# A change to a kernel

A Trainium2 kernel in raw Bass. Each change is traced through the code before it is run; then its result is given, and at the end why.

## The inputs

From the reference program:

~~~python
D_MODEL = 1024
BATCH = 1
SEQ = 128
DEPTH = 2
DEC_BATCH = 1
DEC_SEQ = 1024
PAST_LEN = 128
GRID_W = 64
EPS = 1e-6
CHUNK = 64
Q_BLOCK = 128
MLA_HEADS = 4
Q_LORA = 256
KV_LORA = 128
NOPE_DIM = 64
ROPE_DIM = 32
MLA_V_DIM = 64
ROPE_BASE = 10000.0
MLA_SCALE = (NOPE_DIM + ROPE_DIM) ** -0.5
GLA_HEADS = 4
GLA_DK = 64
GLA_DV = 64
GLA_GATE_RANK = 16
GLA_TAU = 16.0
GDN_HEADS = 8
GDN_DK = 64
GDN_DV = 64
CONV_W = 3
N_EXPERTS = 16
EXPERT_FF = 1024
EC_CAPACITY = 2
MLA_W = MLA_HEADS * MLA_V_DIM
GLA_QK = GLA_HEADS * GLA_DK
GLA_W = GLA_HEADS * GLA_DV
GDN_QK = GDN_HEADS * GDN_DK
GDN_W = GDN_HEADS * GDN_DV
MIX_W = MLA_W + GLA_W + GDN_W
IN_SIZES = (Q_LORA, KV_LORA, ROPE_DIM,
            GLA_QK, GLA_QK, GLA_W, 2 * GLA_GATE_RANK, GLA_W,
            GDN_QK, GDN_QK, GDN_W, GDN_W, 2 * GDN_HEADS, 2 * GDN_HEADS)
IN_DIM = sum(IN_SIZES)
kernel_name = 'hybrid_mla_gla_gdn_ec_flow_step'
~~~

The reference program's inputs, by name, type and shape:

~~~text
x_prompt: float32 [1, 128, 1024]
x_sample: float32 [1, 1024, 1024]
cache_ckv: float32 [1, 2, 128, 128]
cache_krope: float32 [1, 2, 128, 32]
state_gla: float32 [1, 2, 2, 4, 64, 64]
state_gdn: float32 [1, 2, 2, 8, 64, 64]
c: float32 [1, 1024]
c_ctx: float32 [1024]
w_in: float32 [2, 1024, 3552]
mla_q_norm: float32 [2, 256]
mla_wq_b: float32 [2, 256, 384]
mla_kv_norm: float32 [2, 128]
mla_wkv_b: float32 [2, 128, 512]
gla_wg: float32 [2, 2, 16, 256]
gla_bg: float32 [2, 2, 256]
gla_out_norm: float32 [2, 64]
gdn_conv: float32 [2, 3, 1536]
gdn_a_log: float32 [2, 2, 8]
gdn_dt_bias: float32 [2, 2, 8]
gdn_out_norm: float32 [2, 64]
w_out: float32 [2, 1024, 1024]
w_mod: float32 [2, 1024, 6144]
b_mod: float32 [2, 6144]
sandwich_norms: float32 [2, 4, 1024]
w_router: float32 [2, 1024, 16]
w_e1: float32 [2, 16, 1024, 1024]
w_e3: float32 [2, 16, 1024, 1024]
w_e2: float32 [2, 16, 1024, 1024]
~~~

## The kernel

This version passes the check below. Parts that the changes do not touch are left out, as marked.

~~~python
from contextlib import ExitStack, contextmanager
import numpy as np
import concourse.bass as bass
from concourse import mybir
F32 = mybir.dt.float32
I32 = mybir.dt.int32
U32 = mybir.dt.uint32
ALU = mybir.AluOpType
ACT = mybir.ActivationFunctionType
AX = mybir.AxisListType
P = 128
D = 1024
KD = D // P
DEPTH = 2
SEQ = 128
DEC = 1024
PAST = 128
ROWS = SEQ + DEC
TILES = ROWS // P
# ... lines 20 to 30 left out
GQ = H_GLA * GK
# ... lines 32 to 36 left out
E_N = 16
FF = 1024
KF = FF // P
CAP_S = 2 * DEC // E_N
CAP_P = 2 * SEQ // E_N
CAP = CAP_S + CAP_P
# ... lines 43 to 55 left out
class Stage:
# ... lines 57 to 59 left out
    def sb(self, name, shape, dt=F32):
        return self.ctx.enter_context(self.nc.sbuf_tensor(f"{self.name}_{name}_{self.layer}", shape, dt))
    def ps(self, name, shape, dt=F32):
        return self.ctx.enter_context(self.nc.psum_tensor(f"{self.name}_{name}_{self.layer}", shape, dt))
    def sem(self, name):
        s = self.ctx.enter_context(self.nc.semaphore(f"{self.name}_{name}_{self.layer}"))
        self.sems.append(s)
        if not name.endswith("_steps"):
            self.shared(len(self.sems)).sem_inc(s, 1)
        return s
# ... lines 70 to 77 left out
        st = Stage(nc, name, ctx, layer)
# ... lines 79 to 109 left out
WIDE = 4 * 512
# ... lines 111 to 121 left out
def front(nc, T, B, l):
# ... lines 123 to 145 left out
    with stage(nc, "front", l) as st:
# ... lines 147 to 166 left out
        acc, macc = st.ps("acc", [P, 2, 512]), st.ps("macc", [P, 512])
        tr = st.ps("tr", [P, 5, 512])
# ... lines 169 to 172 left out
        gate = flat(keysT)[:, 3 * D:5 * D].rearrange("p (c d) -> p c d", c=2)
        ygain = flat(out)[:, 0:D]
        taps = xflat.rearrange("p (s j t c) -> p s j t c", s=2, j=3, t=3)
        xhat = flat(keysT)[:, 0:3 * D].rearrange("p (s d) -> p s d", s=3)
        sq = flat(values)[:, 0:2 * D].rearrange("p (s d) -> p s d", s=2)
        ksq = flat(out)[:, D:D + 4 * KVL].rearrange("p (t c) -> p t c", t=4)
        turned = tr[:, 0:4, :].rearrange("p (s b) (k c) -> p s (b k) c", s=2, c=P)
# ... lines 180 to 189 left out
        w_in, w_used = ([st.sem(f"{x}{s}") for s in range(2)] for x in ("w_in", "w_used"))
# ... lines 191 to 199 left out
        mixed, conv_done, sq_done, hss_done, hrs_done, y_done = (st.sem(x) for x in (
# ... lines 201 to 208 left out
        with st.block() as block:
            @block.sync
            def _(sp):
# ... lines 212 to 228 left out
                def store_mod(n):
                    sp.wait_ge(row_done, 4 * (n - own_rows) + 5)
                    for q in range(4):
                        c = n * WIDE + q * 512
                        dst = T["mod"][:, c:c + 512] if n < 3 else T["mod_next"][:, q * 512:(q + 1) * 512]
# ... lines 234 to 241 left out
                def load_wide(i):
# ... lines 243 to 245 left out
                    if n < 3:
                        src = wmod[:, k, n * WIDE:(n + 1) * WIDE]
                    else:
                        src = T["w_mod"][l + 1].rearrange("(k p) n -> p k n", p=P)[:, k, 0:WIDE]
# ... lines 250 to 274 left out
                def store_conv(i):
# ... lines 276 to 280 left out
                    dst = T["qkv"][3 * g * P:(3 * g + 3) * P, p * 512:(p + 1) * 512].rearrange("(t p) c -> p t c", p=P)
# ... lines 282 to 813 left out
CH = 64
GROUPS = 5
KEYS_W = 10 * P
def scan(nc, T, B, l):
    H, G, PR = H_GDN, H_GLA, H_GDN // 2
    chunks = [2, 4, 4, 4, 4]
    first = [0, 2, 6, 10, 14]
# ... lines 821 to 838 left out
    with stage(nc, "scan", l) as st:
# ... lines 840 to 853 left out
        RD = st.sb("RD", [P, 2, 4, 2, PR])
        eg = st.sb("eg", [P, 2, 3, 32])
        S = st.sb("S", [P, 2, 2, PR, GK])
# ... lines 857 to 888 left out
        ident, cumB, strB, m64, dsel = B.ident, B.masks[:, 2, :], B.masks[:, 3, :], B.half_mask, B.dsel
# ... lines 890 to 906 left out
        half = lambda i: slice(i * CH, (i + 1) * CH)
        quad = lambda i: slice(i * 32, (i + 1) * 32)
        before, after = [quad(0), quad(3)], [quad(1), quad(2)]
# ... lines 910 to 913 left out
        with st.block() as block:
            @block.sync
            def _(sp):
                def rows(name, d, at, n, c0, c1):
# ... lines 918 to 920 left out
                    src = T[name][r:r + n, c0:c1].rearrange("(m t) c -> t m c", t=CH)
                    return src[:, ::-1, :] if d else src
                def load_gates(g):
# ... lines 924 to 926 left out
                    for d in range(2):
                        dst = lambda x: x[half(d), g % 2, 0:chunks[g] * H].rearrange("p (m h) -> p m h", h=H)
# ... lines 929 to 937 left out
                def load_v(g):
                    if g > 1:
                        sp.wait_ge(av_p, first[g - 1] + 1)
                    for d in range(2):
                        dst = v[half(d), g % 2, 0:chunks[g]].rearrange("p m h e -> p m (h e)")
# ... lines 943 to 949 left out
                def store_gdn(g, m):
                    c = first[g] + m
                    sp.wait_ge(o_v, c + 2)
                    for d in range(2):
                        dst = rows("scan_b" if d else "scan_f", d, c * CH, CH, GQ, 768)
                        sp.dma_start(dst[:, 0, :], od[half(d), c % 2].rearrange("p h e -> p (h e)")).then_inc(od_out[c % 2], 16)
                def store_gla(h):
                    sp.wait_ge(sg_v, 2 * h + 3)
                    for d in range(2):
                        dst = rows("scan_b" if d else "scan_f", d, h * P, P, 0, GQ)
# ... lines 960 to 1385 left out
            def _(act):
# ... lines 1387 to 1392 left out
                def turned(g, i, which, made, done):
# ... lines 1394 to 1456 left out
                def scores(n):
# ... lines 1458 to 1468 left out
                    if n < UNITS:
                        parts = key_parts(n)
                        for c, (at, size) in enumerate(parts):
                            i = turn["scores", n, c]
                            act.wait_ge(made, i + 2)
                            ins = act.activation(prob[:, n % 2, at:at + size], ring[:, i % 2, 0:size], ACT.Copy)
# ... lines 1475 to 1632 left out
            def _(dve):
                own, step = dsem, Steps()
                def state_gates(g):
                    dve.wait_ge(gate_in[g % 2], 64 * (g // 2) + 65)
                    for d in range(2):
                        src = la[half(d), g % 2, 0:chunks[g] * H].rearrange("p (m r a) -> p a m r", r=PR, a=2)
                        for a in range(2):
                            ins = dve.tensor_copy(RD[half(d), a, 0:chunks[g], d, :], src[:, a])
# ... lines 1641 to 1707 left out
                def gla_state(h, m):
# ... lines 1709 to 1715 left out
                    dve.tensor_tensor(SG[:, n], SG[:, n], pA[:, 0:2, 2 * m * CH:2 * (m + 1) * CH].rearrange("p d (r e) -> p d r e", e=GK), ALU.add).then_inc(own, step())
# ... lines 1717 to 1723 left out
                def first_latents(j):
# ... lines 1725 to 1735 left out
                    cos, sin = (B.rope[:, t, j, :].unsqueeze(1).to_broadcast([P, H_MLA, ROPE // 2]) for j in range(2))
# ... lines 1737 to 1741 left out
                    dve.tensor_tensor(qa[:, s, :, NOPE + 1:QD:2], qtmp[:, 2], qtmp[:, 3], ALU.add).then_inc(own, step())
                    dve.wait_ge(own, step.n)
                    dve.sem_inc(qa_v, 1)
                def attend(i):
# ... lines 1746 to 1749 left out
                    if n < UNITS:
                        w = P if unit(n)[1] == 0 else 9 * P
                        c = slice(n % 2, n % 2 + 1)
                        if n >= 2:
                            dve.wait_ge(exp_a, n)
                        dve.tensor_reduce(top[:, c], prob[:, n % 2, 0:w], AX.X, ALU.max).then_inc(own, step())
                        dve.wait_ge(own, step.n)
                        dve.tensor_scalar(mx[:, c], top[:, c], -MLA_SCALE, None, ALU.mult).then_inc(max_v, 1)
                    if 1 <= n <= UNITS:
                        c = slice((n - 1) % 2, (n - 1) % 2 + 1)
# ... lines 1760 to 1871 left out
def mixer_output(nc, T, B, l):
    W3 = 768
    NH = W3 // GK
    with stage(nc, "mixer", l) as st:
        wout = st.sb("wout", [P, KD, D])
        wr = st.sb("wr", [P, KD, E_N])
        gain = st.sb("gain", [P, 2, GK])
        gate, ygain = st.sb("gate", [P, 2, D]), st.sb("ygain", [P, D])
        o = st.sb("o", [P, 2, D])
# ... lines 1881 to 1883 left out
        oT, xT = st.sb("oT", [P, 2, KD, P]), st.sb("xT", [P, 2, KD, P])
        sq = st.sb("sq", [P, 2, D])
        branch = st.sb("branch", [P, D])
        xhat = st.sb("xhat", [P, 2, D])
        mx, den = st.sb("mx", [P, 2]), st.sb("den", [P, 2])
        ex = st.sb("ex", [P, 2, E_N])
        af = st.sb("af", [P, 2, E_N + 2])
        affT = st.sb("affT", [E_N + 2, ROWS])
        acc, ring = st.ps("acc", [P, 2, D]), st.ps("ring", [P, 2, 4, P])
        lg, at = st.ps("lg", [P, 512]), st.ps("at", [P, 512])
        c_in, w_in, r_in, gate_in = (st.sem(x) for x in ("c_in", "w_in", "r_in", "gate_in"))
# ... lines 1895 to 1904 left out
        with st.block() as block:
            @block.sync
            def _(sp):
                def load(t):
# ... lines 1909 to 1912 left out
                    for dst, src in ((o[:, s, 0:256], T["mla_out"][r:r + P, :]), (o[:, s, 256:], T["scan_f"][r:r + P, :]), (ob[:, s], T["scan_b"][r:r + P, :]),
                                     (z[:, s, 0:GQ], T["proj"][q:q + P, C_GZ:C_DQ]), (z[:, s, GQ:], T["proj"][q:q + P, C_DZ:C_DB])):
                        sp.dma_start(dst, src).then_inc(t_in[s], 16)
                load(0)
                wo = T["w_out"][l].rearrange("(k p) n -> p k n", p=P)
                for k in range(0, KD, 2):
                    sp.dma_start(wout[:, k:k + 2], wo[:, k:k + 2]).then_inc(w_in, 16)
                load(1)
                for c in range(2):
                    sp.dma_start(gate[:, c, :], T["mod"][c, 2 * D:3 * D].partition_broadcast(P)).then_inc(gate_in, 16)
# ... lines 1923 to 1930 left out
                for t in range(0, TILES):
                    if t >= 0:
                        sp.wait_ge(xhat_v, t + 2)
                        sp.dma_start(T["xhat"][t * P:(t + 1) * P, :], xhat[:, t % 2]).then_inc(stored[t % 2], 16)
# ... lines 1935 to 1942 left out
            def _(pool):
                own, step = psem, Steps()
                pool.memset(power[:], -0.5).then_inc(own, step())
                def head_scales(t):
                    if has(t):
                        pool.wait_ge(heads_v, t + 2)
                        r = ss[:, t % 2]
                        pool.tensor_scalar(r, r, GK * EPS, None, ALU.add).then_inc(own, step())
                        pool.wait_ge(own, step.n)
                        pool.tensor_tensor(r, r, power[:], ALU.pow).then_inc(heads_p, 1)
                def row_scale(t, i, done, scaled):
                    if has(t):
                        pool.wait_ge(done, t + 2)
                        r = rs[:, t % 2, i:i + 1]
                        pool.tensor_scalar(r, r, D * EPS, None, ALU.add).then_inc(own, step())
# ... lines 1958 to 1964 left out
            def _(act):
                act.dma_start(gain[:, 0, :], T["gla_out_norm"][l].partition_broadcast(P)).then_inc(c_in, 16)
                act.dma_start(gain[:, 1, :], T["gdn_out_norm"][l].partition_broadcast(P)).then_inc(c_in, 16)
                def branch_square(t):
                    act.wait_ge(y_p, t + 2)
                    act.activation(sq[:, 0], acc[:, t % 2], ACT.Square, accum_out=rs[:, t % 2, 0:1]).then_inc(y_a, 1)
                for t in range(-3, TILES + 2):
# ... lines 1972 to 1979 left out
                    if has(t - 2):
                        act.wait_ge(mx_v, t - 2 + 2)
                        act.activation(ex[:, s], lg[:, 0:E_N], ACT.Exp, bias=mx[:, s:s + 1], accum_out=den[:, s:s + 1]).then_inc(ex_a, 1)
                    if has(t + 3):
                        if t + 3 >= 2:
                            act.wait_ge(y_p, t + 1 + 2)
                        for i in range(2):
                            act.wait_ge(o_p, 2 * (t + 3) + i + 2)
                            act.activation(oT[:, 1 - s, 4 * i:4 * i + 4], ring[:, i], ACT.Copy).then_inc(oT_a, 1)
            @block.tensor
            def _(pe):
                def turn_o(t):
                    pe.wait_ge(o_v, t + 2)
                    for i in range(2):
# ... lines 1994 to 1997 left out
                        for k in range(4):
                            c = (4 * i + k) * P
                            mm = pe.transpose(ring[:, i, k, :], o[:, t % 2, c:c + P], B.ident)
                        mm.then_inc(o_p, 1)
                def turn_x(t):
                    pe.wait_ge(xhat_v, t + 2)
                    for i in range(2):
# ... lines 2005 to 2008 left out
                        for k in range(4):
                            c = (4 * i + k) * P
                            mm = pe.transpose(ring[:, i, k, :], xhat[:, t % 2, c:c + P], B.ident)
                        mm.then_inc(x_p, 1)
                def project(t):
                    pe.wait_ge(oT_a, 2 * t + 3)
                    if t == 0:
                        pe.wait_ge(w_in, 65)
                    if t >= 2:
                        pe.wait_ge(acc_v, t)
                    for n in range(2):
                        for k in range(KD):
                            mm = pe.matmul(acc[:, t % 2, n * 512:(n + 1) * 512], oT[:, t % 2, k, :], wout[:, k, n * 512:(n + 1) * 512], start=k == 0, stop=k == KD - 1)
                    mm.then_inc(y_p, 1)
                def route(t):
# ... lines 2024 to 2027 left out
                    for k in range(KD):
                        mm = pe.matmul(lg[:, 0:E_N], xT[:, t % 2, k, :], wr[:, k, :], start=k == 0, stop=k == KD - 1)
                    mm.then_inc(lg_p, 1)
                def turn_affinity(t):
                    pe.wait_ge(af_v, t + 2)
                    pe.wait_ge(at_v, t + 1)
                    pe.transpose(at[0:E_N + 2, 0:P], af[:, t % 2], B.ident).then_inc(at_p, 1)
# ... lines 2035 to 2048 left out
            def _(dve):
                own, step = dsem, Steps()
                dve.memset(af[:], 0.0).then_inc(own, step())
                def head_sums(t):
# ... lines 2053 to 2055 left out
                    dve.tensor_tensor(m, m, ob[:, s], ALU.add).then_inc(own, step())
# ... lines 2057 to 2059 left out
                    dve.tensor_reduce(ss[:, s], ob[:, s].rearrange("p (h e) -> p h e", e=GK), AX.X, ALU.add).then_inc(heads_v, 1)
                    dve.tensor_tensor(m, m, z[:, s], ALU.mult).then_inc(own, step())
                def head_norms(t):
# ... lines 2063 to 2065 left out
                    dve.tensor_tensor(mh[:, 0:H_GLA], mh[:, 0:H_GLA], gain[:, 0:1, :].to_broadcast([P, H_GLA, GK]), ALU.mult).then_inc(own, step())
                    dve.tensor_tensor(mh[:, H_GLA:], mh[:, H_GLA:], gain[:, 1:2, :].to_broadcast([P, H_GDN, GK]), ALU.mult).then_inc(own, step())
                    dve.wait_ge(own, step.n)
                    dve.wait_ge(heads_p, t + 2)
                    dve.tensor_tensor(mh, mh, ss[:, s].unsqueeze(2).to_broadcast([P, NH, GK]), ALU.mult).then_inc(o_v, 1)
                def modulate(t):
# ... lines 2072 to 2074 left out
                    for i in range(2):
                        dve.wait_ge(x_p, 2 * t + i + 2)
                        for k in range(4 * i, 4 * i + 4):
                            ins = dve.tensor_scalar(xT[:, t % 2, k, :], ring[:, i, k % 4, :], B.scale[:, c, 1, k:k + 1], B.shift[:, c, 1, k:k + 1], ALU.mult, ALU.add)
                        ins.then_inc(xT_v, 1)
                def residual(t):
                    s = t % 2
                    if t == 0:
                        dve.wait_ge(gate_in, 49)
                        for c in range(2):
                            dve.scalar_tensor_tensor(gate[:, c, :], gate[:, c, :], float(D) ** 0.5, ygain[:], ALU.mult, ALU.mult).then_inc(own, step())
# ... lines 2086 to 2091 left out
                    dve.scalar_tensor_tensor(branch[:], acc[:, s], rs[:, s, 0:1], gate[:, 1 if t else 0, :], ALU.mult, ALU.mult).then_inc(acc_v, 1)
                    dve.wait_ge(acc_v, t + 2)
                    dve.tensor_tensor(B.x[:, t, :], B.x[:, t, :], branch[:], ALU.add).then_inc(x_v, 1)
                def normalise(t):
# ... lines 2096 to 2100 left out
                    dve.tensor_scalar(xhat[:, s], B.x[:, t, :], rs[:, s, 1:2], float(D) ** 0.5, ALU.mult, ALU.mult).then_inc(xhat_v, 1)
                def largest(t):
                    s = t % 2
                    dve.wait_ge(lg_p, t + 2)
                    dve.tensor_reduce(mx[:, s:s + 1], lg[:, 0:E_N], AX.X, ALU.max).then_inc(own, step())
                    dve.wait_ge(own, step.n)
                    dve.tensor_scalar(mx[:, s:s + 1], mx[:, s:s + 1], -1.0, None, ALU.mult).then_inc(mx_v, 1)
                def affinity(t):
# ... lines 2109 to 2114 left out
                    dve.tensor_scalar(af[:, s, 0:E_N], ex[:, s], den[:, s:s + 1], None, ALU.mult).then_inc(af_v, 1)
                    dve.wait_ge(af_v, t + 2)
                    dve.tensor_copy(B.aff[:, t, :], af[:, s]).then_inc(own, step())
                for t in range(-3, TILES + 4):
# ... lines 2119 to 2122 left out
                    if t == -3:
                        dve.wait_ge(c_in, 33)
                        dve.tensor_scalar(gain[:], gain[:], float(GK) ** 0.5, None, ALU.mult).then_inc(own, step())
# ... lines 2126 to 2129 left out
                    if has(t + 3):
                        head_norms(t + 3)
                    if has(t - 2):
                        largest(t - 2)
                    if has(t - 2):
                        affinity(t - 2)
                    if has(t - 3):
# ... lines 2137 to 2175 stand in the diff
        with st.block() as block:
            @block.sync
            def _(sp):
# ... lines 2179 to 2192 stand in the diff
                sp.wait_ge(row_in, 16 * (E_N + 2) + 1)
            @block.gpsimd
# ... lines 2195 to 2209 stand in the diff
                gather()
                pool.wait_ge(cleared, 16 * TILES + 1)
                def body(e, s, first):
                    pool.wait_ge(turned, e + 2)
                    pool.wait_ge(idx_done, e + 3)
                    pool.sem_inc(passed, 1)
                    gather()
                    if not first:
                        scatter(e - 1)
                turns(pool, body)
                scatter(E_N - 1)
                pool.wait_ge(gathered, l * ((E_N + 1) * 32) + (E_N + 1) * 32)
            @block.tensor
            def _(pe):
                def turn_x(e):
# ... lines 2225 to 2279 stand in the diff
                            turn_x(e + 1)
# ... lines 2281 to 2291 stand in the diff
                for t in range(TILES):
                    act.dma_start(T["moe"][t * P:(t + 1) * P, :], ye[:]).then_inc(cleared, 16)
                def body(e, s, first):
                    for j in range(KF):
                        act.wait_ge(h_prod, e * KF + j + 2)
# ... lines 2297 to 2313 stand in the diff
                    lo, hi = (0, SEQ) if t == 0 else (SEQ, ROWS)
                    a, b = t * P, (t + 1) * P
                    dve.wait_ge(own, step.n)
                    if a > lo:
                        dve.tensor_scalar(junk[:, 0:a - lo], row[:, lo:a], mine, 0.0, ALU.is_ge, ALU.add, accum_out=counts[:, t, 0:1]).then_inc(own, step())
                    dve.tensor_scalar(junk[:, a - lo:hi - lo], row[:, a:hi], mine, 0.0, ALU.is_gt, ALU.add, accum_out=counts[:, t, 1:2]).then_inc(own, step())
                    dve.wait_ge(own, step.n)
                    dve.scalar_tensor_tensor(junk[:, 0:P], row[:, a:b], mine, later[:], ALU.is_equal, ALU.mult, accum_out=counts[:, t, 2:3]).then_inc(own, step())
                def rank_start(e):
                    dve.wait_ge(row_in, 33)
                    dve.tensor_copy(pair[:, :, 1], B.aff[:, :, e]).then_inc(own, step())
                def rank_end():
                    dve.wait_ge(own, step.n)
                    dve.tensor_reduce(rank[:], counts[:], AX.X, ALU.add).then_inc(own, step())
                    dve.wait_ge(own, step.n)
# ... lines 2329 to 2344 stand in the diff
                def modulate(e, s):
# ... lines 2346 to 2367 stand in the diff
                for t in range(4):
                    rank_tile(t)
                modulate(0, 0)
                for t in range(4, TILES):
                    rank_tile(t)
                rank_end()
                dve.wait_ge(cleared, 16 * TILES + 1)
                dve.wait_ge(own, step.n)
                dve.sem_clear(own)
                step.restart()
                def body(e, s, first):
                    for j in range(KF):
                        b = j % 2
                        dve.wait_ge(silu_done, e * KF + j + 2)
# ... lines 2382 to 2415 stand in the diff
    pool_adds = lambda t: sum(u in by_pool for u in range(t + 1))
    with stage(nc, "last", l) as st:
        y = st.sb("y", [P, TILES, D])
        sq = st.sb("sq", [P, 2, D])
        yss, power = st.sb("yss", [P, TILES]), st.sb("power", [P, 1])
        gate, ygain = st.sb("gate", [P, 2, D]), st.sb("ygain", [P, D])
        gate_in, squared, yrs_l, scaled_v, added_l, added_v, stored = (st.sem(x) for x in (
# ... lines 2423 to 2425 left out
        with st.block() as block:
            @block.sync
            def _(sp):
                sp.dma_start(y[:, 0], T["moe"][0:P, :]).then_inc(moe_in[0], 16)
                for c in range(2):
                    sp.dma_start(gate[:, c, :], T["mod"][c, 5 * D:6 * D].partition_broadcast(P)).then_inc(gate_in, 16)
                sp.dma_start(ygain[:], T["sandwich_norms"][l, 3].partition_broadcast(P)).then_inc(gate_in, 16)
                for t in range(1, TILES):
                    sp.dma_start(y[:, t], T["moe"][t * P:(t + 1) * P, :]).then_inc(moe_in[t], 16)
                for t in range(TILES):
# ... lines 2436 to 2439 left out
                    dst = T["y_sample"][0][(t - 1) * P:t * P, :] if t else T["y_prompt"][0]
                    sp.dma_start(dst, B.x[:, t, :]).then_inc(stored, 16)
# ... lines 2442 to 2450 left out
            def _(pool):
                own, step = psem, Steps()
                pool.memset(power[:], -0.5).then_inc(own, step())
                for t in range(TILES + 1):
                    if t < TILES:
                        pool.wait_ge(squared, t + 2)
                        pool.tensor_scalar(yss[:, t:t + 1], yss[:, t:t + 1], D * EPS, None, ALU.add).then_inc(own, step())
                        pool.wait_ge(own, step.n)
                        pool.tensor_tensor(yss[:, t:t + 1], yss[:, t:t + 1], power[:], ALU.pow).then_inc(yrs_l, 1)
                    if t - 1 in by_pool:
                        pool.wait_ge(scaled_v, t - 1 + 2)
                        pool.tensor_tensor(B.x[:, t - 1, :], B.x[:, t - 1, :], y[:, t - 1], ALU.add).then_inc(added_l, 1)
            @block.vector
            def _(dve):
                own, step = dsem, Steps()
                dve.wait_ge(gate_in, 49)
                for t in range(TILES):
                    if t < 2:
                        dve.scalar_tensor_tensor(gate[:, t, :], gate[:, t, :], float(D) ** 0.5, ygain[:], ALU.mult, ALU.mult).then_inc(own, step())
                        dve.wait_ge(own, step.n)
                    dve.wait_ge(yrs_l, t + 2)
                    dve.scalar_tensor_tensor(y[:, t], y[:, t], yss[:, t:t + 1], gate[:, 1 if t else 0, :], ALU.mult, ALU.mult).then_inc(scaled_v, 1)
                    if t not in by_pool:
                        dve.wait_ge(scaled_v, t + 2)
                        dve.tensor_tensor(B.x[:, t, :], B.x[:, t, :], y[:, t], ALU.add).then_inc(added_v, 1)
class Buffers:
    pass
def host_constants():
    j, i = np.arange(P)[:, None], np.arange(P)[None, :]
    up_b = (j >= i).astype(np.float32)
    same = j // CH == i // CH
    masks = np.stack([np.eye(P, dtype=np.float32), up_b, (same & np.where(j < CH, j <= i, j >= i)).astype(np.float32),
                      (same & np.where(j < CH, j > i, j < i)).astype(np.float32)], 1)
    half = ROPE // 2
    freqs = (ROPE_BASE ** (-np.arange(0, half, 2, dtype=np.float32) / half)).astype(np.float32)
    t = np.arange(DEC)
    row, col = (t // GRID_W).astype(np.float32), (t % GRID_W).astype(np.float32)
    ang = np.concatenate([row[:, None] * freqs, col[:, None] * freqs], -1)
# ... lines 2489 to 2499 stand in the diff
        ("new_gdn", (1, DEPTH, 2, H_GDN, GK, GK))]
SCRATCH = [("mod", (2, 6 * D)), ("mod_next", (2, 2 * D)), ("xs", (ROWS, D)), ("proj", (ROWS + 3, IN_DIM)), ("qkv", (ROWS, 3 * DQ)), ("gates", (ROWS, 32)),
           ("gla_la", (ROWS, 2 * GQ)), ("mla_out", (ROWS, 256)), ("keys", (H_MLA, P, 10 * P)), ("vals", (H_MLA, P, 10 * VD)), ("qT", (H_MLA, P, ROWS)), ("scan_f", (ROWS, 768)), ("scan_b", (ROWS, 768)),
           ("xhat", (ROWS, D)), ("affT", (E_N + 2, ROWS)), ("moe", (ROWS, D))]
def build(nc, T, last_stage=99):
    with ExitStack() as ctx:
        B = Buffers()
        sb = lambda n, s: ctx.enter_context(nc.sbuf_tensor(n, s, F32))
        B.gathered = ctx.enter_context(nc.semaphore("gathered"))
        B.scattered = ctx.enter_context(nc.semaphore("scattered"))
        B.x = sb("x_res", [P, TILES, D])
# ... lines 2511 to 2519 stand in the diff
        B.scale = sb("scale", [P, 2, 2, KD])
        B.shift = sb("shift", [P, 2, 2, KD])
        B.qss = sb("qss", [P, TILES])
        B.aff = sb("aff", [P, TILES, E_N + 2])
        ctx.enter_context(nc.allow_non_contiguous_dma(reason="small tables are turned on the way in"))
        load_constants(nc, T, B)
# ... lines 2526 to 2535 left out
def kernel(**inputs):
# ... lines 2537 to 2539 left out
    arrays, T = {}, {}
    for name, a in {**inputs, **host_constants()}.items():
        arrays[f"in_{name}"] = np.ascontiguousarray(a)
        T[name] = nc.dram_tensor(f"in_{name}", arrays[f"in_{name}"].shape, F32, kind="ExternalInput").ap()
    for name, shape in OUTS:
        T[name] = nc.dram_tensor(f"out_{name}", shape, F32, kind="ExternalOutput").ap()
    for name, shape in SCRATCH:
        T[name] = nc.dram_tensor(f"scratch_{name}", shape, F32, kind="Internal").ap()
# ... lines 2548 to 2550 left out
~~~

## The check

Each version is built for the chip and then run in the instruction-level simulator with its race detector on. The run must end, and the outputs must be finite and agree with the reference within bounds. A version can fail by a data race, a semaphore race, a deadlock, NaN or inf, wrong values, a read of memory that it has not written, or a refusal by the build. The simulator fills memory that was never written with NaN and refuses most reads of bytes that still belong to an earlier tile. The race detector takes semaphore waits and drains, with what follows from them, as order. Queue order serves between TensorE's matmuls and transposes, except in the row-tile case below; on another engine it does not order a compute instruction's write after an earlier compute instruction's read, whatever the distance. It also counts as data races, when nothing orders them, two engines on one PSUM bank and 32-partition quadrant, reads included; two matmuls from different row tiles of one tiling mode into one bank and quadrant; and two Pool instructions in which different Q7 cores both read or both write the same 16 partitions, the cores being counted from each operand's start partition. A wait on an engine's compute instruction covers its earlier compute instructions. Most reads of SBUF or PSUM bytes last written under another tensor's name are refused, padding included.

## Change 1, to the kernel above

~~~diff
--- before.py
+++ after.py
@@ -2137,39 +2137,51 @@
                         dve.wait_ge(at_p, t - 3 + 2)
                         dve.tensor_copy(affT[:, (t - 3) * P:(t - 2) * P], at[0:E_N + 2, 0:P]).then_inc(at_v, 1)
 def experts(nc, T, B, l):
-    RING = 4
-    PER = KF // RING
+    RING = 3
+    WIDTH = 2
+    PER = KF // WIDTH
     PER_BANK = 512 // CAP
     with stage(nc, "ffn", l) as st:
-        w1, w3, w2 = (st.sb(x, [P, RING, KD, P]) for x in ("w1", "w3", "w2"))
-        xe, xp = st.sb("xe", [P, D]), st.sb("xp", [CAP_P, D])
+        w1, w3 = (st.sb(x, [P, RING, KD, WIDTH * P]) for x in ("w1", "w3"))
+        w2 = st.sb("w2", [P, RING, WIDTH, D])
+        xe, xp = st.sb("xe", [P, D]), st.sb("xp", [P, P])
         g_idx, s_idx = st.sb("g_idx", [P, 2], I32), st.sb("s_idx", [P, 2], I32)
         xT = st.sb("xT", [P, 2, KD, CAP])
         en = st.sb("en", [P, 2, CAP])
         hT = st.sb("hT", [P, 2, CAP])
-        yT = st.sb("yT", [P, KD, CAP])
-        ye, yp = st.sb("ye", [P, D]), st.sb("yp", [CAP_P, D])
+        yT, yTp = st.sb("yT", [P, KD, CAP_S]), st.sb("yTp", [P, KD, CAP_P])
+        ye, yp = st.sb("ye", [P, D]), st.sb("yp", [P, P])
         row, row0 = st.sb("row", [P, ROWS]), st.sb("row0", [P, ROWS])
         junk = st.sb("junk", [P, DEC])
         counts = st.sb("counts", [P, TILES, 3])
         rank = st.sb("rank", [P, TILES])
         sel = st.sb("sel", [P, TILES, P])
-        pair = st.sb("pair", [P, TILES, 2])
+        pair = st.sb("pair", [P, TILES, 32])
+        found = st.sb("found", [P, 2 * P])
         later = st.sb("later", [P, P])
-        token, gate = st.sb("token", [P, 2, E_N + 2]), st.sb("gate", [P, 2, E_N + 2])
+        picks = st.sb("picks", [P, E_N + 2, 4])
         acc, hb = st.ps("acc", [P, 3, 512]), st.ps("hb", [P, 2, 512])
         tr, trp = st.ps("tr", [P, D]), st.ps("trp", [P, 512])
-        slot_s, slot_p = trp[:, 0:2], trp[0:CAP_P, 2:4]
+        xpT, ypT = trp[:, 0:P], trp[:, P:2 * P]
+        found_s, found_p = trp[:, 2 * P:3 * P], trp[0:32, 3 * P:4 * P]
+        slot_s, slot_p = trp[:, 2 * P:3 * P], trp[:, 3 * P:3 * P + 32]
         w_in = [st.sem(f"w_in{i}") for i in range(RING)]
         w_used = [st.sem(f"w_used{i}") for i in range(RING)]
         idx_done, turned, xT_done, h_prod, silu_done, h_done, yT_done = (
             st.sem(x) for x in ("idx_done", "turned", "xT_done", "h_prod", "silu_done", "h_done", "yT_done"))
         y_turned, y_done, rows_added, passed = (st.sem(x) for x in ("y_turned", "y_done", "rows_added", "passed"))
-        half_done = st.sem("half_done")
-        row_in, ranked, sel_done, picked = (st.sem(x) for x in ("row_in", "ranked", "sel_done", "picked"))
+        row_in, ranked, sel_done, summed, copied, picked = (st.sem(x) for x in ("row_in", "ranked", "sel_done", "summed", "copied", "picked"))
         zeroed, cleared, dsem = st.sem("zeroed"), st.sem("cleared"), st.sem("dve_steps")
         gathered, scattered = B.gathered, B.scattered
         part = lambda c: acc[:, c // PER_BANK, (c % PER_BANK) * CAP:(c % PER_BANK + 1) * CAP]
+        pieces = lambda name: T[name].rearrange("r (k c) -> (r k) c", c=P)
+        def by_piece(b):
+            n = min(PER_BANK, KD - b * PER_BANK)
+            return slice(b * PER_BANK, b * PER_BANK + n), acc[:, b, 0:n * CAP].rearrange("p (k c) -> p k c", c=CAP)
+        def slot_of(e, j):
+            return (e * PER + j // WIDTH) % RING
+        def fills(e, j):
+            return (e * PER + j // WIDTH) // RING
         def turns(eng, body):
             for e in range(E_N):
                 body(e, e % 2, e == 0)
@@ -2179,14 +2191,14 @@
                 for e, to in enumerate((row0, row)):
                     sp.dma_start(to[:], T["affT"][e:e + 1, :].to_broadcast([P, ROWS])).then_inc(row_in, 16)
                 def body(e, s, first):
-                    for j in range(KF):
-                        r = j % RING
-                        c = slice(j * P, (j + 1) * P)
-                        sp.wait_ge(w_used[r], e * PER + j // RING + 1)
-                        sp.dma_start(w1[:, r], T["w_e1"][l, bass.ds(e, 1), :, c].rearrange("a (k p) n -> p (a k) n", p=P)).then_inc(w_in[r], 16)
-                        sp.dma_start(w3[:, r], T["w_e3"][l, bass.ds(e, 1), :, c].rearrange("a (k p) n -> p (a k) n", p=P)).then_inc(w_in[r], 16)
-                        sp.dma_start(w2[:, r].rearrange("p k n -> p (k n)"), T["w_e2"][l, bass.ds(e, 1), c, :].rearrange("a p n -> p (a n)")).then_inc(w_in[r], 16)
-                        if j == 1:
+                    for j in range(0, KF, WIDTH):
+                        r = slot_of(e, j)
+                        c = slice(j * P, (j + WIDTH) * P)
+                        sp.wait_ge(w_used[r], fills(e, j) + 1)
+                        sp.dma_start(w1[:, r], T["w_e1"][l, e, :, c].rearrange("(k p) n -> p k n", p=P)).then_inc(w_in[r], 16)
+                        sp.dma_start(w3[:, r], T["w_e3"][l, e, :, c].rearrange("(k p) n -> p k n", p=P)).then_inc(w_in[r], 16)
+                        sp.dma_start(w2[:, r], T["w_e2"][l, e, c, :].rearrange("(a p) n -> p a n", p=P)).then_inc(w_in[r], 16)
+                        if j == 0:
                             sp.wait_ge(ranked, e + 3)
                             sp.dma_start(row[:], T["affT"][bass.ds(e + 2, 1), :].to_broadcast([P, ROWS])).then_inc(row_in, 16)
                 turns(sp, body)
@@ -2195,15 +2207,15 @@
             def _(pool):
                 pool.memset(ye[:], 0.0).then_inc(zeroed, 1)
                 def gather():
-                    for dst, n, k in ((xe, P, 0), (xp, CAP_P, 1)):
-                        at = bass.IndirectOffsetOnAxis(ap=g_idx[0:n, k:k + 1].bitcast(U32), axis=0)
-                        pool.indirect_dma_start(dst[:], None, T["xhat"], at).then_inc(gathered, 16)
+                    for dst, src, k in ((xe, T["xhat"], 0), (xp, pieces("xhat"), 1)):
+                        at = bass.IndirectOffsetOnAxis(ap=g_idx[:, k:k + 1].bitcast(U32), axis=0)
+                        pool.indirect_dma_start(dst[:], None, src, at).then_inc(gathered, 16)
                 def scatter(e):
                     pool.wait_ge(y_done, e + 2)
                     pool.sem_inc(passed, 1)
-                    for src, n, k in ((ye, P, 0), (yp, CAP_P, 1)):
-                        at = bass.IndirectOffsetOnAxis(ap=s_idx[0:n, k:k + 1].bitcast(U32), axis=0)
-                        pool.indirect_dma_start(T["moe"], at, src[:], None, compute_op=ALU.add).then_inc(scattered, 16)
+                    for src, dst, k in ((ye, T["moe"], 0), (yp, pieces("moe"), 1)):
+                        at = bass.IndirectOffsetOnAxis(ap=s_idx[:, k:k + 1].bitcast(U32), axis=0)
+                        pool.indirect_dma_start(dst, at, src[:], None, compute_op=ALU.add).then_inc(scattered, 16)
                     pool.wait_ge(scattered, l * (E_N * 32) + (e * 32 + 32))
                     pool.sem_inc(rows_added, 1)
                 pool.wait_ge(idx_done, 2)
@@ -2225,55 +2237,54 @@
                     pe.wait_ge(gathered, l * ((E_N + 1) * 32) + (e * 32 + 32))
                     for k in range(KD):
                         pe.transpose(tr[:, k * P:(k + 1) * P], xe[:, k * P:(k + 1) * P], B.ident)
+                    pe.transpose(xpT, xp[:], B.ident).then_inc(turned, 1)
+                def turn_y(e):
+                    pe.wait_ge(yT_done, e * 2 + 3)
                     for k in range(KD):
-                        mm = pe.transpose(trp[:, k * CAP_P:(k + 1) * CAP_P], xp[:, k * P:(k + 1) * P], B.ident[0:CAP_P, 0:CAP_P])
-                    mm.then_inc(turned, 1)
-                def turn_y(e, half):
-                    if half == 0:
-                        pe.wait_ge(yT_done, e * 2 + 3)
-                        for k in range(KD):
-                            pe.transpose(tr[:, k * P:(k + 1) * P], yT[:, k, 0:CAP_S], B.ident)
-                    else:
-                        pe.wait_ge(half_done, e + 2)
-                    for k in range(4):
-                        mm = pe.transpose(trp[0:CAP_P, k * P:(k + 1) * P], yT[:, 4 * half + k, CAP_S:], B.ident)
-                    mm.then_inc(y_turned, 1)
-                def pick(e):
+                        pe.transpose(tr[:, k * P:(k + 1) * P], yT[:, k, :], B.ident)
+                    pe.transpose(ypT, yTp[:].rearrange("p k n -> p (k n)"), B.ident).then_inc(y_turned, 1)
+                def sum_picks(e):
                     pe.wait_ge(sel_done, e + 2)
                     for t in range(1, TILES):
-                        pe.matmul(slot_s, sel[:, t, :], pair[:, t, :], start=t == 1, stop=t == TILES - 1)
-                    pe.matmul(slot_p, sel[:, 0, 0:CAP_P], pair[:, 0, :], start=True, stop=True).then_inc(picked, 1)
-                pick(0)
+                        q = (t - 1) % 4
+                        pe.matmul(trp[32 * q:32 * q + 32, 2 * P:3 * P], pair[:, t, :], sel[:, t, :], start=t <= 4, stop=t > 4)
+                    pe.matmul(found_p, pair[:, 0, :], sel[:, 0, 0:CAP_P].unsqueeze(1).to_broadcast([P, KD, CAP_P]), start=True, stop=True).then_inc(summed, 1)
+                def turn_picks(e):
+                    pe.wait_ge(copied, e + 2)
+                    pe.transpose(slot_s, found[:, 0:P], B.ident)
+                    pe.transpose(slot_p, found[0:32, P:2 * P], B.ident[0:32, 0:32]).then_inc(picked, 1)
+                sum_picks(0)
+                turn_picks(0)
                 turn_x(0)
                 def body(e, s, first):
                     def up_products(j):
-                        r, b = j % RING, j % 2
-                        pe.wait_ge(w_in[r], (e * PER + j // RING) * 48 + 49)
+                        r, b, c = slot_of(e, j), j % 2, (j % WIDTH) * P
+                        if j % WIDTH == 0:
+                            pe.wait_ge(w_in[r], fills(e, j) * 48 + 49)
                         if j >= 2:
                             pe.wait_ge(h_done, e * KF + j)
                         for i, w in enumerate((w1, w3)):
                             for k in range(KD):
-                                mm = pe.matmul(hb[:, b, i * CAP:(i + 1) * CAP], w[:, r, k, :], xT[:, s, k, :], start=k == 0, stop=k == KD - 1)
+                                mm = pe.matmul(hb[:, b, i * CAP:(i + 1) * CAP], w[:, r, k, c:c + P], xT[:, s, k, :], start=k == 0, stop=k == KD - 1)
                         mm.then_inc(h_prod, 1)
                     def down_products(j):
-                        r, b = j % RING, j % 2
+                        r, b = slot_of(e, j), j % 2
                         pe.wait_ge(h_done, e * KF + j + 2)
                         for c in range(KD):
-                            mm = pe.matmul(part(c), w2[:, r, c, :], hT[:, b, :], start=j == 0 and c % PER_BANK == 0,
+                            mm = pe.matmul(part(c), w2[:, r, j % WIDTH, c * P:(c + 1) * P], hT[:, b, :], start=j == 0 and c % PER_BANK == 0,
                                            stop=j == KF - 1, skip_group_check=True)
-                        mm.then_inc(w_used[r], 1)
+                        if j % WIDTH == WIDTH - 1:
+                            mm.then_inc(w_used[r], 1)
                     pe.wait_ge(xT_done, e + 2)
                     up_products(0)
                     if not first:
-                        turn_y(e - 1, 0)
+                        turn_y(e - 1)
                     up_products(1)
                     if first:
-                        pick(1)
-                    else:
-                        pe.wait_ge(yT_done, e * 2 + 1)
+                        sum_picks(1)
                     down_products(0)
-                    if not first:
-                        turn_y(e - 1, 1)
+                    if first:
+                        turn_picks(1)
                     for j in range(2, KF):
                         if j == 6:
                             pe.wait_ge(y_done, e + 1)
@@ -2281,11 +2292,11 @@
                         up_products(j)
                         down_products(j - 1)
                     pe.wait_ge(xT_done, e + 3)
-                    pick(e + 2)
+                    sum_picks(e + 2)
                     down_products(KF - 1)
+                    turn_picks(e + 2)
                 turns(pe, body)
-                turn_y(E_N - 1, 0)
-                turn_y(E_N - 1, 1)
+                turn_y(E_N - 1)
             @block.scalar
             def _(act):
                 act.wait_ge(zeroed, 2)
@@ -2297,17 +2308,20 @@
                         if not (first and j < 2):
                             act.wait_ge(h_done, e * KF + j)
                         act.activation(en[:, j % 2], hb[:, j % 2, 0:CAP], ACT.Silu).then_inc(silu_done, 1)
-                    act.wait_ge(w_used[RING - 1], e * PER + PER + 1)
+                    act.wait_ge(w_used[slot_of(e, KF - 1)], fills(e, KF - 1) + 2)
                     for b in (1, 2):
-                        n = min(PER_BANK, KD - b * PER_BANK)
-                        ins = act.activation(yT[:, b * PER_BANK:b * PER_BANK + n, :].rearrange("p k n -> p (k n)"), acc[:, b, 0:n * CAP], ACT.Copy)
+                        k, y = by_piece(b)
+                        act.activation(yT[:, k, :], y[:, :, 0:CAP_S], ACT.Copy)
+                        ins = act.activation(yTp[:, k, :], y[:, :, CAP_S:], ACT.Copy)
                     ins.then_inc(yT_done, 1)
                 turns(act, body)
             @block.vector
             def _(dve):
                 own, step = dsem, Steps()
                 dve.memset(counts[:], 0.0).then_inc(own, step())
+                dve.memset(pair[:], 0.0).then_inc(own, step())
                 dve.tensor_tensor(later[:], B.masks[:, 1, :], B.ident, ALU.subtract).then_inc(own, step())
+                dve.wait_ge(own, step.n)
                 dve.tensor_copy(pair[:, :, 0], B.ids[:, 0:TILES]).then_inc(own, step())
                 def rank_tile(t, row=row):
                     mine = pair[:, t, 1:2]
@@ -2329,16 +2343,22 @@
                     dve.sem_inc(ranked, 1)
                     slots = B.ids[:, TILES:TILES + P].unsqueeze(1).to_broadcast([P, TILES, P])
                     dve.tensor_tensor(sel[:], slots, rank[:].unsqueeze(2).to_broadcast([P, TILES, P]), ALU.is_equal).then_inc(sel_done, 1)
+                def copy_picks(e):
+                    dve.wait_ge(summed, e + 2)
+                    dve.tensor_copy(found[:, 0:P], found_s).then_inc(own, step())
+                    dve.tensor_copy(found[0:32, P:2 * P], found_p).then_inc(own, step())
+                    dve.wait_ge(own, step.n)
+                    dve.sem_inc(copied, 1)
                 def rank_picked(e):
                     dve.wait_ge(picked, e + 2)
-                    for src, n, k in ((slot_s, P, 0), (slot_p, CAP_P, 1)):
-                        dve.tensor_copy(token[0:n, k, bass.ds(e, 1)], src[:, 0:1]).then_inc(own, step())
-                        dve.tensor_copy(gate[0:n, k, bass.ds(e, 1)], src[:, 1:2]).then_inc(own, step())
+                    by_slot = slot_s.rearrange("p (q c) -> p c q", c=32)
+                    dve.tensor_reduce(picks[:, e, 0:2], by_slot[:, 0:2, :], AX.X, ALU.add).then_inc(own, step())
+                    dve.tensor_scalar(picks[:, e, 2:3], slot_p[:, 0:1], float(KD), B.piece, ALU.mult, ALU.add).then_inc(own, step())
+                    dve.tensor_copy(picks[:, e, 3:4], slot_p[:, 1:2]).then_inc(own, step())
                 def index(idx, e, signal):
                     if step.count:
                         dve.wait_ge(own, step.n)
-                    dve.tensor_copy(idx[:, 0:1], token[:, 0, bass.ds(e, 1)]).then_inc(own, step())
-                    dve.tensor_copy(idx[0:CAP_P, 1:2], token[0:CAP_P, 1, bass.ds(e, 1)]).then_inc(own, step())
+                    dve.tensor_copy(idx[:], picks[:, e, 0:4:2]).then_inc(own, step())
                     dve.wait_ge(own, step.n)
                     if signal:
                         dve.sem_inc(signal, 1)
@@ -2346,22 +2366,22 @@
                     dve.wait_ge(turned, e + 2)
                     for k in range(KD):
                         dve.tensor_scalar(xT[:, s, k, 0:CAP_S], tr[:, k * P:(k + 1) * P], B.scale[:, 1, 1, k:k + 1], B.shift[:, 1, 1, k:k + 1], ALU.mult, ALU.add).then_inc(own, step())
-                    tp = trp[:, 0:KD * CAP_P].rearrange("p (k n) -> p k n", n=CAP_P)
+                    tp = xpT.rearrange("p (k n) -> p k n", n=CAP_P)
                     sc, sh = (a[:, 0, 1, :].unsqueeze(2).to_broadcast([P, KD, CAP_P]) for a in (B.scale, B.shift))
                     dve.tensor_tensor(xT[:, s, :, CAP_S:], tp, sc, ALU.mult).then_inc(own, step())
                     dve.wait_ge(own, step.n)
                     dve.tensor_tensor(xT[:, s, :, CAP_S:], xT[:, s, :, CAP_S:], sh, ALU.add).then_inc(xT_done, 1)
-                def output(e, half):
-                    dve.wait_ge(y_turned, e * 2 + half + 2)
-                    if half == 0:
-                        dve.tensor_scalar(ye[:], tr[:], gate[:, 0, bass.ds(e, 1)], None, ALU.mult).then_inc(own, step())
-                    dve.tensor_scalar(yp[:, half * 512:(half + 1) * 512], trp[0:CAP_P, :], gate[0:CAP_P, 1, bass.ds(e, 1)], None, ALU.mult).then_inc(own, step())
-                    dve.wait_ge(own, step.n)
-                    dve.sem_inc(half_done if half == 0 else y_done, 1)
+                def output(e):
+                    dve.wait_ge(y_turned, e + 2)
+                    dve.tensor_scalar(ye[:], tr[:], picks[:, e, 1:2], None, ALU.mult).then_inc(own, step())
+                    dve.tensor_scalar(yp[:], ypT, picks[:, e, 3:4], None, ALU.mult).then_inc(own, step())
+                    dve.wait_ge(own, step.n)
+                    dve.sem_inc(y_done, 1)
                 rank_start(0)
                 for t in range(TILES):
                     rank_tile(t, row0)
                 rank_end()
+                copy_picks(0)
                 rank_picked(0)
                 index(g_idx, 0, idx_done)
                 rank_start(1)
@@ -2382,34 +2402,36 @@
                         dve.tensor_tensor(hT[:, b, :], en[:, b], hb[:, b, CAP:2 * CAP], ALU.mult).then_inc(h_done, 1)
                         if j == 0:
                             if first:
+                                copy_picks(1)
                                 rank_picked(1)
                             dve.tensor_copy(pair[:, :, 1], B.aff[:, :, e + 2]).then_inc(own, step())
                             index(g_idx, e + 1, idx_done)
                             if not first:
                                 dve.wait_ge(rows_added, e)
                                 index(s_idx, e - 1, None)
-                                output(e - 1, 0)
+                                output(e - 1)
                             dve.wait_ge(row_in, e * 16 + 49)
-                        if j == 1 and not first:
-                            output(e - 1, 1)
                         if j == 5:
                             modulate(e + 1, 1 - s)
                         if j == 6:
                             rank_end()
                         for t in ((), (0, 1), (2, 3), (4, 5), (6, 7), (8,), (), ())[j]:
                             rank_tile(t)
+                    copy_picks(e + 2)
+                    dve.wait_ge(w_used[slot_of(e, KF - 1)], fills(e, KF - 1) + 2)
+                    k, y = by_piece(0)
+                    dve.tensor_copy(yT[:, k, :], y[:, :, 0:CAP_S]).then_inc(own, step())
+                    dve.tensor_copy(yTp[:, k, :], y[:, :, CAP_S:]).then_inc(own, step())
+                    dve.wait_ge(own, step.n)
+                    dve.sem_inc(yT_done, 1)
                     rank_picked(e + 2)
-                    dve.wait_ge(w_used[RING - 1], e * PER + PER + 1)
-                    dve.tensor_copy(yT[:, 0:PER_BANK, :].rearrange("p k n -> p (k n)"), acc[:, 0, 0:PER_BANK * CAP]).then_inc(own, step())
                     dve.wait_ge(own, step.n)
                     dve.sem_clear(own)
                     step.restart()
-                    dve.sem_inc(yT_done, 1)
                 turns(dve, body)
                 dve.wait_ge(rows_added, E_N)
                 index(s_idx, E_N - 1, None)
-                output(E_N - 1, 0)
-                output(E_N - 1, 1)
+                output(E_N - 1)
 def last_residual(nc, T, B):
     l = DEPTH - 1
     by_pool = (2, 4, 6, 8)
@@ -2489,11 +2511,12 @@
     rope = np.stack([np.cos(ang), np.sin(ang)], 1).astype(np.float32)
     rope = np.concatenate([np.stack([np.ones((P, half)), np.zeros((P, half))], 1).astype(np.float32), rope])
     rope = np.ascontiguousarray(rope.reshape(TILES, P, 2, half).transpose(1, 0, 2, 3))
-    ids = np.zeros((P, TILES + P + 2 + CH), np.float32)
+    ids = np.zeros((P, TILES + P + 2 + CH + 1), np.float32)
     ids[:, :TILES] = np.arange(ROWS).reshape(TILES, P).T
     ids[:, TILES:TILES + P] = np.arange(P)[None, :]
     ids[:, TILES + P:TILES + P + 2] = np.arange(P)[:, None] // CH == np.arange(2)[None, :]
-    ids[:, TILES + P + 2:] = np.where(j < CH, j <= np.arange(CH), j - CH >= np.arange(CH))
+    ids[:, TILES + P + 2:TILES + P + 2 + CH] = np.where(j < CH, j <= np.arange(CH), j - CH >= np.arange(CH))
+    ids[:, -1] = np.arange(P) // CAP_P
     return {"masks": masks, "rope": rope, "ids": ids}
 OUTS = [("y_prompt", (1, SEQ, D)), ("y_sample", (1, DEC, D)), ("new_ckv", (1, DEPTH, SEQ, KVL)),
         ("new_krope", (1, DEPTH, SEQ, ROPE)), ("new_gla", (1, DEPTH, 2, H_GLA, GK, GK)),
@@ -2511,9 +2534,10 @@
         B.masks = sb("masks_sb", [P, 4, P])
         B.ident = B.masks[:, 0, :]
         B.rope = sb("rope_sb", [P, TILES, 2, ROPE // 2])
-        B.ids = sb("ids_sb", [P, TILES + P + 2 + CH])
+        B.ids = sb("ids_sb", [P, TILES + P + 2 + CH + 1])
         B.dsel = B.ids[:, TILES + P:TILES + P + 2]
-        B.half_mask = B.ids[:, TILES + P + 2:]
+        B.half_mask = B.ids[:, TILES + P + 2:TILES + P + 2 + CH]
+        B.piece = B.ids[:, TILES + P + 2 + CH:]
         B.zero = sb("zero", [P, 32])
         B.ones = sb("ones", [P, P])
         B.eps = sb("eps", [P, 1])
~~~

### Trace

1. The diff in order.
- Buffers: RING 4 to 3, WIDTH 2, PER 4. `w1`, `w3`, `w2` reshaped; `xp`, `yp` become [128,128]; `yTp`, `found`, `picks` are new; `pair` widens to 32; `token` and `gate` go.
- `trp` (one bank) now holds `xpT` 0:128, `ypT` 128:256, `found_s`/`slot_s` 256:384, and `found_p`/`slot_p` from 384.
- Semaphores: `half_done` out, `summed` and `copied` in.
- SP: paired weight loads, row load at j=0.
- Pool: piece-wise gather and scatter.
- PE: `pick` splits into `sum_picks` and `turn_picks`; `turn_y` becomes one call; `w_used` rises per pair.
- ACT: copies split into `yT` and `yTp`.
- DVE: `copy_picks`, new `rank_picked`, one `output`; the `yT_done` increment moves.
- Constants: one more `ids` column, `B.piece`.

2. Space. Weights go from 49152 to 2*3*8*256*4 + 3*2*1024*4 = 73728 bytes. The printed ffn tensors sum to about 120 KB and `x_res` is 36864, so the printed part is far below 208 KiB. The full total is left open. PSUM: acc 3, hb 2, tr 2, trp 1 = 8 banks.

3. Weight ring. Expert 0 uses slots 0,1,2,0 and expert 1 uses 1,2,0,1. For e=0, j=6: fills 1, SP waits `w_used[0]` >= 2, which `down_products(1)` gives. PE waits `w_in[0]` >= 97 = 1+2*48. For e=15, j=6: 63//3=21, slot 0, and PE waits 1057 = 1+22*48. The end wait on slot (e,7), `fills + 2`, needs the increment of j=7. Closed. SP's row load at e=1 needs `ranked` >= 4, given at e=0, j=6 by `rank_end()`, whose weights were issued earlier. No cycle.

4. Piece indices. `xhat` viewed as (r k) rows of 128 has row token*8+k. `found_p` repeats 16 slots eight times, so column 16k+c is slot c. `rank_picked` computes token*KD + `B.piece`, with piece = p//16. The transpose of `xp` gives columns 16k+c, and `tp` splits them by n=16. `yTp` flattened as (k n) returns the same order. Distinct tokens give distinct scatter rows. Closed.

5. Sums in quadrants. For t=1..8, q=(t-1)%4; t=1..4 start and t=5..8 accumulate, each in its own 32 partitions. By the Trainium skill's PSUM page, `first_mm` clears the bits of the bank by written quadrant, so the four open groups do not disturb each other. `found_p` starts in quadrant 0 after t=5 has finished adding, and clears bits only, so the data stays. After the transpose, column 32q+c of `slot_s` holds quadrant q, field c; `by_slot[:, 0:2, :]` sums over q. Fields 2..31 of `pair` are zeroed, and `dve.wait_ge(own, step.n)` precedes the ids copy. `found` is written in full where it is read.

6. Does the next rank write `pair` while PE reads it? At e=0, `copy_picks(1)` waits `summed` >= 3 before the copy for e+2. At later trips `copy_picks(e+2)` precedes the next body's copy. Closed.

7. Now the `trp` bank. PE writes and DVE reads it, so each pair needs an order.
- Start: `sum_picks(0)`; `copy_picks(0)` after `summed`; `turn_picks(0)` after `copied`; `rank_picked(0)` after `picked`; `turn_x(0)` after `gathered`, which follows `idx_done`, which follows those reads.
- e=0: `xT_done` >= 2 covers `modulate(0)`, then `sum_picks(1)`, `copied` >= 3, `turn_picks(1)`. `rank_picked(1)` precedes `idx_done` 3, hence the gather, hence `turn_x(1)` at j=6. Closed.
- End of e=0: PE waits `xT_done` >= 3, runs `sum_picks(2)`, `down_products(7)`, `turn_picks(2)`.

8. What follows on both engines at the end of e=0? DVE order:
`copy_picks(e + 2)`, the wait on `w_used`, two copies, `dve.sem_inc(yT_done, 1)`, then `rank_picked(e + 2)`.
`rank_picked(2)` waits `picked` >= 4 and then reads `slot_s` and `slot_p`, on all 128 partitions of `trp`.
PE order after `turn_picks(2)`: body 1 waits `xT_done` >= 3 (already met), `up_products(0)`, then `turn_y(0)`. Its only wait is `pe.wait_ge(yT_done, e * 2 + 3)`, that is 3. It ends with `pe.transpose(ypT, ...)` into `trp[:, 128:256]`, all quadrants.

9. Does `yT_done` = 3 cover `rank_picked(2)`? It starts at 1; ACT adds one, and DVE adds one before `rank_picked(2)` is issued. So no.

10. Is there another path? `up_products(0)` waits only `w_in[1]` >= fills(1,0)*48+49 = 97, since 4//3 = 1. That load waits for `w_used[1]`, a PE increment from e=0. The `h_done` wait applies for j >= 2 only. `h_done` of expert 1, which DVE raises after `rank_picked(2)`, is first needed at `down_products(0)`, after `turn_y`. The `passed`, `gathered` and `copied` semaphores are not waited on there. No printed line orders the DVE reads with the `ypT` write. `up_products(0)` and eight transposes may separate them in time, but that is no wait.

11. The columns differ (128:256 against 256:416), so the bytes are disjoint. The Trainium skill's PSUM page says TensorE writing while VectorE reads one bank × quadrant collides even at disjoint columns. The check counts this as a data race. It recurs at every expert boundary and at the last `turn_y(E_N - 1)`.

12. Other places. `turn_y` writes `tr` after `modulate` read it, covered by `xT_done`; `output(e-1)` reads `tr` and `ypT` before `y_done`, awaited at j=6 as `e + 1`. The `acc` banks are released by both `yT_done` increments, and `turn_y` awaits them before `down_products(0)`. The final semaphore clear follows `dve.wait_ge(own, step.n)`. `picks` is read after a wait on `own`.

13. `slot_p` uses 32 input rows and `slot_s` uses 128. These are not two row tiles of one tiling mode, so that rule does not bite.

14. Weighing. No wrong value, cycle or build fault shows in the printed lines. The fault met first is the unordered bank sharing between DVE's `rank_picked(e + 2)` and PE's `ypT` transpose, opened by moving the DVE's `yT_done` increment ahead of the picked reads. The forecast is a PSUM bank conflict reported as a data race at the boundary from expert 0 to expert 1.

Verdict before the run: it fails with a data race (chance of passing: 8 in 100).

### Result

The version failed with a data race.

~~~text
PsumBankConflict: PSUM bank conflict (core 0): PE WRITE(ffn_trp_0) and the earlier DVE READ(ffn_trp_0) both use PSUM bank 7, partitions 0-31, and nothing orders them: the earlier instruction is DVE instruction #1136 and engine PE is only synchronized with DVE instructions through #1133.
Prior Instruction I-17404 : DVE TensorCopy out=[dt.float32@ffn_picks_0_set+11:[[72, 128], [1, 1]]] in=[dt.float32@ffn_trp_0_set+385:[[512, 128], [1, 1]]]  update:S[ffn_dve_steps_0]++1
Current Instruction I-13018 :  PE Matmult out=[dt.float32@ffn_trp_0_set+128:[[512, 128], [1, 128]]] in=[dt.float32@masks_sb_set:[[512, 128], [1, 128]], dt.float32@ffn_yTp_0_set:[[128, 128], [1, 128]]] start_tensor_calc=True stop_tensor_calc=True is_transpose=True tile_size=(128, 128) tile_position=(0, 0)  update:S[ffn_y_turned_0]++1
~~~

## Trying a fix

Steps 8 to 11 found it: the earlier read, DVE #1136, is `rank_picked(2)`'s copy of `ffn_trp_0` at column 385; the PE write at column 128 is `ypT`. PE knows DVE only through #1133, so `yT_done` must rise after those reads finish.

~~~diff
--- before.py
+++ after.py
@@ -2423,8 +2423,7 @@
                     dve.tensor_copy(yT[:, k, :], y[:, :, 0:CAP_S]).then_inc(own, step())
                     dve.tensor_copy(yTp[:, k, :], y[:, :, CAP_S:]).then_inc(own, step())
+                    rank_picked(e + 2)
                     dve.wait_ge(own, step.n)
                     dve.sem_inc(yT_done, 1)
-                    rank_picked(e + 2)
-                    dve.wait_ge(own, step.n)
                     dve.sem_clear(own)
                     step.restart()
~~~

`turn_y(e)` waits for a `yT_done` count that now follows the wait on `rank_picked(e + 2)`, at every boundary and at the last `turn_y`. No cycle arises: `picked` needs `copied`, which `copy_picks(e + 2)` has already raised, and `turn_picks(e + 2)` precedes `turn_y(e)` on PE. Counts and space stay the same. The remaining risk is a later fault that the early stop hid, such as one in left-out lines or the numerical comparison. Chance of passing: 87 in 100.

The patched version passed the check.

The pass confirms that `yT_done`, raised after the wait on `rank_picked(e + 2)`, gives the order that the check found missing; the patched version was not run on a chip. The patch cures the fault, at expert boundaries and before `turn_y(E_N - 1)`. It gives up only the release of `yT_done` ahead of the picked reads, and keeps the paired weights and the piece-wise gather. The printed code shows no other place to mend.

## Why change 1 failed

The deciding rule goes by PSUM bank and 32-partition quadrant, not by bytes. It is in the Trainium skill's PSUM page, and the check applies it.

Before the change, `dve.sem_inc(yT_done, 1)` stood after `rank_picked(e + 2)` and a wait on `own`, which protected these reads. On a chip, the page measured such an overlap as error 1004, and colliding readers mostly got wrong data; whether these two accesses overlap in time was not run.

The trace in hindsight. Steps 8 to 10 decided it, by following both engines past the end of body 0 and looking for a second path; they hold. Step 11 supplied the rule and holds too.

Step 2 left the full SBUF total open. The patched version, with the same tensors, was built and passed, which settles that doubt.

The recurrence that step 11 claims at later experts follows from the code, but the failing run stopped at the first boundary and did not show it. No second fault came to light.

To carry over. When a semaphore increment moves ahead of other work on its engine, or small results are packed into a shared PSUM bank, list every access of that bank by bank and quadrant, and check that a wait orders each two accesses of one bank and quadrant from different engines, reads included, even at disjoint columns.
